# A change to a kernel

A Trainium2 kernel in raw Bass. Each change is traced through the code before it is run; then its result is given, and at the end why.

## The inputs

From the reference program:

~~~python
D_MODEL = 1024
BATCH = 1
SEQ = 256
DEPTH = 2
CHUNK = 64
Q_BLOCK = 128
N_EVEN = (DEPTH + 1) // 2
N_ODD = DEPTH // 2
DN_ALPHA = (2.0 * DEPTH) ** 0.25
DN_BETA = (8.0 * DEPTH) ** -0.25
LN_EPS = 1e-5
RMS_EPS = 1e-6
GLA_HEADS = 4
GLA_DK = 64
GLA_DV = 128
GLA_GATE_RANK = 16
GLA_TAU = 16.0
GLA_QK = GLA_HEADS * GLA_DK
GLA_V = GLA_HEADS * GLA_DV
GLA_SPLITS = (GLA_QK, GLA_QK, GLA_V, GLA_V, GLA_GATE_RANK)
GLA_IN = sum(GLA_SPLITS)
GLA_OFFSETS = tuple(int(o) for o in np.cumsum(GLA_SPLITS)[:-1])
RW_HEADS = 8
RW_N = 64
RW_W = RW_HEADS * RW_N
RW_DECAY_RANK = 64
RW_A_RANK = 64
RW_GATE_RANK = 160
RW_GN_EPS = 64e-5
RW_SPLITS = (RW_W, RW_W, RW_W, RW_DECAY_RANK, RW_A_RANK, RW_GATE_RANK)
RW_IN = sum(RW_SPLITS)
RW_OFFSETS = tuple(int(o) for o in np.cumsum(RW_SPLITS)[:-1])
EVEN_IN = GLA_IN + RW_IN
EVEN_MIX = GLA_V + RW_W
MLA_HEADS = 16
MLA_NOPE = 64
MLA_ROPE = 32
MLA_V = 64
MLA_Q_RANK = 768
MLA_KV_RANK = 256
MLA_MIX = MLA_HEADS * MLA_V
DEPTH_2 = 1
def setup_inputs(seed=0):
    out = dict(first_inputs(seed))
    for name, value in second_inputs(seed + 1).items():
        if name != "x":
            out[name + "_2"] = value
    return out
def setup_inputs(seed=0):
    import zlib
    import numpy as np
    out = dict(_drawn_inputs(seed))
    spreads = {}
    factors = {'gla_gate_w2': 4.094,
     'gla_gate_b': 8.0,
     'gla_norm_g': 8.0,
     'rwkv_w2': 3.735,
     'rwkv_a0': 8.0,
     'rwkv_k_k': 8.0,
     'rwkv_k_a': 8.0,
     'rwkv_r_k': 4.03,
     'rwkv_ln_g': 8.0,
     'rwkv_ln_b': 8.0,
     'mla_q_norm_g': 8.0,
     'mla_kv_norm_g': 8.0,
     'sinks_2': 8.0,
     'b1_2': 6.953,
     'b2_2': 8.0}
    for name, (base, spread) in spreads.items():
        noise = np.random.default_rng([zlib.crc32(name.encode()), seed]).standard_normal(out[name].shape)
        drawn = base * np.exp(spread * noise) if base else spread * noise
        out[name] = __import__('jax').numpy.asarray(drawn.astype(out[name].dtype))
    for name, factor in factors.items():
        out[name] = (out[name] * factor).astype(out[name].dtype)
    return out
~~~

## The kernel

This version passes the check below. Parts that the changes do not touch are left out, as marked.

~~~python
from contextlib import ExitStack
import numpy as np
import concourse.bass as bass
from concourse import mybir
P = 128
S = 256
D = 1024
F32 = mybir.dt.float32
F32R = mybir.dt.float32r
I32 = mybir.dt.int32
ALU = mybir.AluOpType
ACT = mybir.ActivationFunctionType
# ... lines 13 to 61 left out
    def wait_ge(self, *_):
        return self
    def then_inc(self, *_):
        return self
# ... lines 66 to 93 left out
    def dma_start(self, *_, **__):
        return self
class Book:
    def __init__(self, make):
        self.make, self.sems, self.count, self.steps = make, {}, {}, {}
    def up(self, name, *steps, by=1):
        if name not in self.sems:
            self.sems[name] = self.make(name)
        self.count[name] = self.count.get(name, 0) + by
        for step in steps:
            assert self.sealed or step not in self.steps or step == "rows", step
            self.steps[step] = (name, self.count[name])
        return self.sems[name], by
    def at(self, step):
        name, value = self.steps[step] if self.sealed else self.steps.get(step, (None, 1))
        return self.sems.get(name), value
# ... lines 110 to 113 left out
        self.sealed, self.count = True, {}
# ... lines 115 to 120 left out
        before = self.held.get(i)
# ... lines 122 to 127 left out
def program(nc, a):
    ctx = ExitStack()
    with ctx:
# ... lines 131 to 133 left out
        up, at, now = book.up, book.at, book.now
# ... lines 135 to 140 left out
        XH = sb("XH", [P, 8, S], F32R)
        XL = sb("XL", [P, 8, S], F32R)
        XT = (XH, XL)
        TF = sb("TF", [P, 2, 512])
        CST = sb("CST", [P, WIDE])
        VEC = sb("VEC", [P, 2, P])
# ... lines 147 to 202 left out
        def plan_piece(piece):
            j, k0 = piece // 4, 2 * (piece % 4)
            place_of["ada", piece] = len(pieces)
# ... lines 206 to 245 left out
        order = {i: n for n, i in enumerate(weights)}
# ... lines 247 to 261 left out
        def ahead(tag, k, on=True):
# ... lines 263 to 293 left out
        def sp_piece(e, i):
            if i >= NRAW:
                e.wait_ge(*at(("raw free", i - NRAW)))
            e.dma_start(raw(i), pieces[i][0]).then_inc(*up(f"ring{i % NRAW}", ("raw", i), by=16))
# ... lines 298 to 322 left out
        def pe_rows(e, tag, kc, n, xT, xready, bias=None, between=None):
# ... lines 324 to 329 left out
            for k0 in range(0, kc, per):
# ... lines 331 to 336 left out
                for t in range(2):
                    for j, (o, m) in enumerate(parts):
# ... lines 339 to 341 left out
                        for c in range(k0, k1):
                            if (t, j) == (0, 0) and (c == k0 or c % 2 == 0):
                                e.wait_ge(*at(xready(c // 2)))
                            k = mm3(e, b, cut(xT, ALL, c, slice(t * P, t * P + P)),
                                    cut(hilo, ALL, c - k0, slice(o, o + m)), c == 0, c == kc - 1 and bias is None)
                        if k1 == kc and bias is not None:
                            k = e.matmul(b, ones1, bias[0:1, o:o + m], start=False, stop=True)
# ... lines 349 to 375 left out
        def dve_halves(e, tag, dst, c_n):
            for c in range(0, c_n, 2):
# ... lines 378 to 380 left out
                e.tensor_tensor(lo, flat_bank(use), hi.bitcast(F32), ALU.subtract).then_inc(
                    *up("rest", ("xt", use), ("free", use)))
        def tf_half(v):
            return TF[:, v, :].rearrange("p (c t) -> p c t", c=2)
        def act_scaled(e, tag, dst, scale, shift, before, tf_before):
            for c in range(2, 8, 4):
                use = (tag, c // 2)
                e.wait_ge(*at(("full", use)))
                step = tf_before if c == 2 else ("xt", (tag, c // 2 - 2))
                if step is not None:
                    e.wait_ge(*at(step))
                for i in range(2):
                    x, y = ps(use)[:, i * 256:i * 256 + 256], TF[:, 1, i * 256:i * 256 + 256]
                    if shift is None:
                        k = e.activation(y, x, ACT.Copy, scale=scale(c + i))
                    else:
                        k = e.activation(y, x, ACT.Identity, bias=shift(c + i), scale=scale(c + i))
                k.then_inc(*up("first", ("scaled", use), ("free", use)))
                for v in range(2):
                    use = (tag, c // 2 - 1 + v)
                    e.wait_ge(*at(("scaled", use)))
                    if c == 2 and v == 0:
                        for step in before:
                            e.wait_ge(*at(step))
                    e.activation(dst[0][:, c - 2 + 2 * v:c + 2 * v, :], tf_half(v), ACT.Copy).then_inc(
                        *up("first", ("first", use)))
        def dve_scaled(e, tag, dst, scale, shift, tf_before):
            for c in range(0, 8, 4):
                use = (tag, c // 2)
                e.wait_ge(*at(("full", use)))
                step = tf_before if c == 0 else ("xt", (tag, c // 2 - 2))
                if step is not None:
                    e.wait_ge(*at(step))
                for i in range(2):
                    x, y = ps(use)[:, i * 256:i * 256 + 256], TF[:, 0, i * 256:i * 256 + 256]
                    if shift is None:
                        k = e.tensor_scalar(y, x, scale(c + i), None, ALU.mult)
                    else:
                        k = e.tensor_scalar(y, x, scale(c + i), shift(c + i), ALU.mult, ALU.add)
                k.then_inc(*up("rest", ("scaled", use), ("free", use)))
                for v in range(2):
                    use = (tag, c // 2 + v)
                    hi, lo = (x[:, c + 2 * v:c + 2 * v + 2, :] for x in dst)
                    e.wait_ge(*at(("first", use)))
                    e.tensor_tensor(lo, tf_half(v), hi.bitcast(F32), ALU.subtract).then_inc(
                        *up("rest", ("xt", use)))
        def xt_step(tag):
            return lambda c: ("xt", (tag, c))
# ... lines 429 to 450 left out
        def act_residual(e, i):
            for t in range(2):
                rs, off_ = STAT[:, t, 14:15], STAT[:, t, 15:16]
                e.wait_ge(*at(("moments", i, t)))
                e.activation(rs, STAT[:, t, 13:14], ACT.Sqrt, bias=eps_ln, scale=1.0).then_inc(
# ... lines 456 to 458 left out
                e.activation(x, x, ACT.Identity, bias=off_, scale=rs).then_inc(*up("root", ("xn act", i, t)))
# ... lines 460 to 465 left out
        def pool_gain_rows(e, i):
            g = a["ln_g"].rearrange("a b d -> (a b) d")[i:i + 1, :]
            b = a["ln_b"].rearrange("a b d -> (a b) d")[i:i + 1, :]
            e.dma_start(GB[:, 0, :], g.to_broadcast([P, D])).then_inc(*up("gains", by=16))
            e.dma_start(GB[:, 1, :], b.to_broadcast([P, D])).then_inc(*up("gains", ("gains", i), by=16))
# ... lines 471 to 485 left out
        def act_norm(e, i, tf_before):
            act_scaled(e, f"n{i}", XT, ln_scale(i), ln_shift(i), [xt_free[f"n{i}"]], tf_before)
        def dve_norm(e, i, tf_before):
            dve_scaled(e, f"n{i}", XT, ln_scale(i), ln_shift(i), tf_before)
# ... lines 490 to 546 left out
        def bc(name):
            return cst(name).unsqueeze(1).to_broadcast([P, 4, P])
# ... lines 549 to 554 left out
        def sp_start(e):
# ... lines 556 to 558 left out
            def rows_of(half, r, src, n):
                full = n // P
                if full:
                    e.dma_start(VR[r:r + full, half, :], src[:, 0:full * P].rearrange("a (r p) -> (a r) p", p=P)
                                ).then_inc(*up("rows", by=16))
                if n % P:
                    e.dma_start(VR[r + full:r + full + 1, half, 0:n % P], src[:, full * P:n]
                                ).then_inc(*up("rows", by=16))
# ... lines 567 to 569 left out
            e.dma_start(VR[14:15, 0, 96:128], a["rwkv_mu"][:, 1792:1824]).then_inc(*up("rows", by=16))
            rows_of(0, 27, a["rwkv_r_k"].rearrange("a h n -> a (h n)"), 512)
            e.dma_start(VR[31:63, 0, :], a["ln_g"].rearrange("a b (r p) -> (a b r) p", p=P)).then_inc(*up("rows", by=16))
            e.dma_start(VR[63:95, 0, :], a["ln_b"].rearrange("a b (r p) -> (a b r) p", p=P)).then_inc(*up("rows", by=16))
# ... lines 574 to 577 left out
            e.dma_start(VR[80:112, 1, :], a["norm_gains_2"].rearrange("a b (r p) -> (a b r) p", p=P)
                        ).then_inc(*up("rows", by=16))
            e.dma_start(VR[112:120, 1, :], a["c_2"].rearrange("a (r p) -> (a r) p", p=P)
                        ).then_inc(*up("rows", "rows", by=16))
            e.dma_start(CST[:, P:], a["consts"][:, P:]).then_inc(*up("consts", "consts", by=16))
            e.dma_start(GW2[0:16, :], a["gla_gate_w2"][0]).then_inc(*up("even", by=16))
            e.dma_start(W2A2[0:64, :], a["rwkv_w2"][0]).then_inc(*up("even", by=16))
            e.dma_start(W2A2[64:128, :], a["rwkv_a2"][0]).then_inc(*up("even", by=16))
            e.dma_start(G2[:, 0, :], a["rwkv_g2"][0, 0:128, :]).then_inc(*up("even", by=16))
            e.dma_start(G2[96:128, 1, :], a["rwkv_g2"][0, 128:160, :]).then_inc(*up("even", by=16))
            e.dma_start(LNG, a["rwkv_ln_g"].to_broadcast([P, 512])).then_inc(*up("even", by=16))
            e.dma_start(LNB, a["rwkv_ln_b"].to_broadcast([P, 512])).then_inc(*up("even", by=16))
            e.dma_start(GNG, a["gla_norm_g"].to_broadcast([P, 128])).then_inc(*up("even", by=16))
            e.dma_start(RW0[0:1, 0:512], a["rwkv_w0"]).then_inc(*up("even", by=16))
            e.dma_start(RW0[0:1, 512:768], a["gla_gate_b"]).then_inc(*up("even", "even", by=16))
# ... lines 593 to 605 left out
        def act_start(e):
            e.dma_start(X, a["x"].rearrange("b (t p) d -> p (b t) d", p=P)).then_inc(*up("x", "x", by=16))
            e.dma_start(CST[:, 0:P], a["consts"][:, 0:P]).then_inc(*up("ident", "ident", by=16))
            act_split(e, weights[0])
            act_halves(e, "x0", XT, 8, [])
        def dve_start(e):
            dve_split(e, weights[0])
            dve_halves(e, "x0", XT, 8)
# ... lines 614 to 625 left out
        def pe_shift(e, i0, n):
            pe_columns(e, f"rw{i0}", n, XT, xt_step("x0"))
# ... lines 628 to 693 left out
        def act_gates(e):
# ... lines 695 to 700 left out
            for i in range(4):
# ... lines 702 to 704 left out
                e.activation(AA[:, i, :], ps(("a", i))[:, 0:256], ACT.Sigmoid, bias=vec(0, 23 + i)).then_inc(
# ... lines 706 to 855 left out
        def act_turns(e):
# ... lines 857 to 862 left out
            for t in range(2):
# ... lines 864 to 869 left out
                e.activation(e_, e_, ACT.Ln, bias=one_col).then_inc(*up("low", ("ln", t)))
# ... lines 871 to 949 left out
        def dve_bonus(e, t):
# ... lines 951 to 954 left out
            e.tensor_tensor(BON[:, t].rearrange("p (h n) -> p h n", h=8), VT[:, t, :].rearrange("p (h n) -> p h n", h=8),
                            SML[:, 8 + 8 * t:16 + 8 * t].unsqueeze(2).to_broadcast([P, 8, 64]), ALU.mult
# ... lines 957 to 1031 left out
        def dve_chunk(e, step):
# ... lines 1033 to 1042 left out
            elif step == 3:
                e.wait_ge(*at(("full", "s0")))
                for j in range(2):
                    pr = slice(64 * j, 64 * j + 64)
                    e.tensor_tensor(S0[pr, :, :],
                                    ps("s0")[pr, :].rearrange("p (i v) -> p i v", i=4)[:, :, 64 * j:64 * j + 64],
                                    SML[pr, 0:4].unsqueeze(2).to_broadcast([64, 4, 64]), ALU.mult).then_inc(
# ... lines 1050 to 1061 left out
        def b8(v):
            return v.unsqueeze(2).to_broadcast([P, 8, 64])
        def dve_group_norm(e, t):
# ... lines 1065 to 1075 left out
            e.tensor_reduce(va, tm, AX, ALU.add).then_inc(*up("gn", ("spread", t)))
# ... lines 1077 to 1084 left out
        def act_group_norm(e, t):
            va = SML[:, 40 + 16 * t:48 + 16 * t]
            e.wait_ge(*at(("spread", t)))
            e.activation(va, va, ACT.Sqrt, bias=eps_gn, scale=1.0 / 64).then_inc(*up("levels", ("gn root", t)))
# ... lines 1089 to 1145 left out
        def dve_gla_products(e, lv):
            for j in range(2):
                use = ("gp", lv, j)
                e.wait_ge(*at(("full", use)))
                if lv < 7:
                    name = "ident" if lv < 0 else f"lvl{lv}"
                    mask = cst(name).bitcast(I32).unsqueeze(1).to_broadcast([P, 4, P])
# ... lines 1153 to 1161 left out
        def pool_gla_gate(e):
            for t in range(2):
# ... lines 1164 to 1166 left out
                e.tensor_tensor(gg, gg, GNG.unsqueeze(1).to_broadcast([P, 4, P]), ALU.mult).then_inc(
# ... lines 1168 to 1209 left out
        def pe_mix(e):
# ... lines 1211 to 1225 left out
            pe_rows(e, "mix", 8, 1024, OT, lambda c: ("xt", ("tob", c)) if c < 2 else ("xt", ("toa", c - 2)),
                    between={4: lambda e: pe_transposed(e, "toa", O, 4, lambda t: [("on", t)])})
        def act_mix(e):
# ... lines 1229 to 1232 left out
            for t in range(2):
# ... lines 1234 to 1244 left out
                e.activation(ss, ss, ACT.Sqrt, bias=eps_rms, scale=1.0 / 128).then_inc(*up("levels", ("ss", t)))
# ... lines 1246 to 1250 left out
        def dve_mix(e):
# ... lines 1252 to 1254 left out
            for t in range(2):
# ... lines 1256 to 1261 left out
                e.tensor_tensor(o, ps(("oa", t)).rearrange("p (h n) -> p h n", h=4),
                                ss.unsqueeze(2).to_broadcast([P, 4, P]), ALU.mult).then_inc(*up("gn", ("free", ("oa", t))))
# ... lines 1264 to 1279 left out
        def pool_modulation_start(e, layer):
            e.wait_ge(*at(("full", (f"n{2 * layer}", 3))))
            j = 2 + 3 * layer
            e.dma_start(G12[:, layer, :], a["b_ada_2"][:, 1024 * j:1024 * j + 1024].to_broadcast([P, D])
                        ).then_inc(*up(f"ada{layer}", by=16))
            e.dma_start(GN, a["norm_gains_2"][0, 1 + 2 * layer:2 + 2 * layer, :].to_broadcast([P, D])
                        ).then_inc(*up(f"ada{layer}", ("gate rows", layer), by=16))
        def dve_modulation_piece(e, piece, i):
# ... lines 1288 to 1294 left out
            for c in range(2):
                if k0 + c == 0:
                    k = e.tensor_scalar(acc, w[:, c, :], CSL[:, 0:1], None, ALU.mult)
                else:
                    e.wait_ge(*now("ada"))
                    k = e.scalar_tensor_tensor(acc, w[:, c, :], CSL[:, k0 + c:k0 + c + 1], acc, ALU.mult, ALU.add)
                steps = [("raw free", i)] if c else []
                if c and k0 == 6:
                    steps.append(("ada", j))
                k.then_inc(*up("ada", *steps))
        def pe_modulation_column(e, j):
            acc = ACCA[:, j % 2, :]
            if j in (2, 5):
                for o in (0, 512):
                    b = bank(e, ("mod", j, o))
                    e.wait_ge(*at(("ada", j)))
# ... lines 1311 to 1314 left out
            e.wait_ge(*at(("ada", j)))
# ... lines 1316 to 1318 left out
        def dve_modulation_column(e, j):
            if j in (2, 5):
                g = G12[:, j // 3, :]
                for o in (0, 512):
# ... lines 1323 to 1326 left out
                    e.tensor_tensor(g[:, o:o + 512], ps(use), g[:, o:o + 512], ALU.add).then_inc(*up("ada", ("free", use)))
                    e.wait_ge(*now("ada"))
                    e.tensor_tensor(g[:, o:o + 512], g[:, o:o + 512], GN[:, o:o + 512], ALU.mult).then_inc(
                        *up("ada", ("gate", j // 3, o)))
# ... lines 1331 to 1334 left out
            if j in (1, 4):
                k.then_inc(*up("ada", ("free", use)))
                e.wait_ge(*now("ada"))
                e.scalar_tensor_tensor(MOD[:, 8 * j:8 * j + 8], MOD[:, 8 * j:8 * j + 8], 1.0,
                                       VEC[:, 1, 80 + 16 * (j // 3):88 + 16 * (j // 3)], ALU.add, ALU.mult).then_inc(
                    *up("ada", ("mod in", j)))
            else:
                k.then_inc(*up("ada", ("free", use), ("mod in", j)))
        HT = halves(0, 22, 256)
        UP = XN[:, 0, :].rearrange("p (a b) -> p a b", a=2)
        def pe_ffn(e, layer, i, along=None):
            for j in range(0, 22, 2):
                if along and j in along:
                    along[j](e)
                if j == 14:
                    pe_modulation_column(e, 3 * layer)
                for g in range(2):
                    tag = ("gu", layer, j, g)
                    w = place_of[tag, 0]
                    hilo = split(w)
                    b = bank(e, tag)
                    e.wait_ge(*at(("lo", w)))
                    for h in range(2):
                        for c in range(8):
                            if (j, g, h) == (0, 0, 0) and c % 2 == 0:
                                e.wait_ge(*at(("xt", (f"n{i - 1}", c // 2))))
                            k = mm3(e, b[:, 256 * h:256 * h + 256], cut(hilo, ALL, c, slice(h * P, h * P + P)),
                                    cut(XT, ALL, c), c == 0, c == 7)
                    k.then_inc(*up("products", ("used", w), ("full", tag)))
            pe_rows(e, ("down", layer), 22, 1024, HT, lambda c: ("ht", layer, 2 * c),
                    between={6: lambda e: pe_modulation_column(e, 3 * layer + 1),
                             20: lambda e: pe_modulation_column(e, 3 * layer + 2)})
            pe_norm(e, i) if i < 3 else None
# ... lines 1368 to 1387 left out
        def dve_ffn(e, layer, i, along=None):
            for j in range(0, 22, 2):
                if along and j in along:
                    along[j](e)
                if j == 14:
                    dve_modulation_column(e, 3 * layer)
                u = UP[:, (j // 2) % 2, :]
                for g in range(2):
                    dve_split(e, ahead(("gu", layer, j, g), 0))
                tag = ("gu", layer, j, 1)
                hi, lo = (x[:, j:j + 2, :].rearrange("p c t -> p (c t)") for x in HT)
                e.wait_ge(*at(("full", tag)))
                e.wait_ge(*at(("silu", layer, j)))
                e.tensor_tensor(u, ps(tag), u, ALU.mult).then_inc(*up("swiglu", ("h", layer, j), ("free", tag)))
                e.wait_ge(*at(("h first", layer, j)))
                e.tensor_tensor(lo, u, hi.bitcast(F32), ALU.subtract).then_inc(*up("swiglu", ("ht", layer, j)))
            for k0 in range(0, 22, 2):
                if k0 in (6, 20):
                    dve_modulation_column(e, 3 * layer + (1 if k0 == 6 else 2))
                dve_split(e, ahead(("down", layer), k0, k0 < 20))
            dve_residual(e, ("down", layer), i, x_after(i - 1))
# ... lines 1409 to 1414 left out
        carve.off += 4096
        MK = carve(384)
        PS_ = carve(2)
        FR = carve(16)
        CS = carve(2, 2, 16)
        RT = carve(2, 4, 16)
        ST_MLA = carve(256)
        CQ = carve(2, 1056)
        R2 = carve(2, 2, 256)
        assert carve.off <= SPLITS - 2096
        QK = [place(ct + 512 * i, 512) for i in range(4)]
        PR_MLA = [place(ct + 2048 + 512 * i, 2, 256) for i in range(2)] + [
            XN[:, i // 2, 512 * (i % 2):512 * (i % 2) + 512].rearrange("p (a b) -> p a b", a=2) for i in range(4)]
        PX_MLA = place(ct + 3072, 2, 512)
        def h16(x):
            return x.rearrange("p (h n) -> p h n", h=16)
        def pool_mla_start(e):
            for step in x_after(1):
                e.wait_ge(*at(step))
            e.wait_ge(*at(("used", place_of[("down", 0), 20])))
            e.dma_start(MK, a["mla_mask"]).then_inc(*up("odd", by=16))
            e.dma_start(FR, a["rope_freq"]).then_inc(*up("odd", "odd", by=16))
            e.dma_start(PI_, a["positions"].rearrange("b (t p) -> p (b t)", p=P), allow_slow_non_contiguous=True
                        ).then_inc(*up("pos", "positions", by=16))
        def pe_mla_projections(e):
            pe_rows(e, "min", 8, 1024, XT, xt_step("n1"))
# ... lines 1441 to 1446 stand in the diff
            for k0 in range(0, 8, 2):
                act_split(e, ahead("min", k0, k0 < 6))
            for t in range(2):
                e.wait_ge(*at(("full", ("min", t, 1))))
                e.activation(CQ[:, t, 512:1024], ps(("min", t, 1)), ACT.Copy).then_inc(
                    *up("mla", ("p", t, 512), ("free", ("min", t, 1))))
            act_split(e, ahead("mpe", 0))
            for t in range(2):
                for j, n in enumerate((768, 256)):
                    acc = ST_MLA[:, 2 * t + j:2 * t + j + 1]
                    e.wait_ge(*at(("cq sum", t, j)))
                    e.activation(acc, acc, ACT.Sqrt, bias=eps_rms, scale=1.0 / n).then_inc(*up("mla", ("cq root", t, j)))
            act_scaled(e, "cq", CT, lambda c: vec(0, 95 + c), None, [], ("xt", ("n1", 3)))
            for t in range(2):
                n_, ang = RT[:, t, 1, :], RT[:, t, 0, :]
                e.wait_ge(*at(("angle", t)))
                e.activation(CS[:, t, 1, :], ang, ACT.Sin).then_inc(*up("mla"))
                e.activation(n_, ang, ACT.Sin, scale=0.5).then_inc(*up("mla", ("sine", t)))
            for k0 in range(6):
                act_split(e, ahead("mqb", k0, k0 < 5))
            for t in range(2):
                for j in range(3):
                    use = ("mqb", t, j)
                    e.wait_ge(*at(("full", use)))
                    e.activation(QQ[:, t, 512 * j:512 * j + 512], ps(use), ACT.Copy, scale=MLA_SCALE).then_inc(
                        *up("mla", ("free", use), *([("q", t)] if j == 2 else [])))
# ... lines 1473 to 1483 left out
        def dve_rope(e, x, t, n):
            pr = x.rearrange("p h (i two) -> p h i two", two=2)
            x1, x2 = pr[:, :, :, 0], pr[:, :, :, 1]
            cos = CS[:, t, 0, :].unsqueeze(1).to_broadcast([P, n, 16])
            sin = CS[:, t, 1, :].unsqueeze(1).to_broadcast([P, n, 16])
# ... lines 1489 to 1526 left out
        def dve_mla_projections(e):
            for k0 in range(0, 8, 2):
                dve_split(e, ahead("min", k0, k0 < 6))
            for t in range(2):
                e.wait_ge(*at(("full", ("min", t, 0))))
                e.tensor_copy(CQ[:, t, 0:512], ps(("min", t, 0))).then_inc(*up("cq", ("p", t, 0), ("free", ("min", t, 0))))
            dve_split(e, ahead("mpe", 0))
            for t in range(2):
                e.wait_ge(*at(("full", ("mpe", t, 0))))
                e.tensor_copy(CQ[:, t, 1024:1056], ps(("mpe", t, 0))[:, 0:32]).then_inc(
                    *up("cq", ("p", t, 1024), ("free", ("mpe", t, 0))))
            for t in range(2):
                e.wait_ge(*at(("p", t, 512)))
                for j, (lo, n) in enumerate(((0, 768), (768, 256))):
                    acc = ST_MLA[:, 2 * t + j:2 * t + j + 1]
                    c = CQ[:, t, lo:lo + n]
                    e.wait_ge(*now("cq"))
                    e.tensor_tensor_reduce(QQ[:, t, lo:lo + n], c, c, 1.0, 0.0, ALU.mult, ALU.add, acc).then_inc(
                        *up("cq", ("cq sum", t, j)))
                    e.wait_ge(*at(("cq root", t, j)))
                    e.reciprocal(acc, acc).then_inc(*up("cq"))
                    e.wait_ge(*now("cq"))
                    e.tensor_scalar(c, c, acc, None, ALU.mult).then_inc(*up("cq", *([("cq", t)] if j else [])))
            dve_scaled(e, "cq", CT, lambda c: vec(0, 95 + c), None, ("xt", ("n1", 2)))
            dve_angles(e)
            for k0 in range(6):
                dve_split(e, ahead("mqb", k0, k0 < 5))
            for t in range(2):
                e.wait_ge(*at(("q", t)))
                dve_rope(e, h16(QQ[:, t, :])[:, :, 64:96], t, 16).then_inc(*up("rope", ("qr", t)))
                kp = CQ[:, t, 1024:1056].unsqueeze(1)
                dve_rope(e, kp, t, 1).then_inc(*up("rope"))
# ... lines 1559 to 1564 stand in the diff
        class Attention:
            def __init__(self, tag, q_of, k_of, v_of, mask_of, q_ready, v_ready, pr, px, st, sink, mask_ready, out,
                         heads=False):
                self.tag, self.q_of, self.k_of, self.v_of, self.mask_of = tag, q_of, k_of, v_of, mask_of
                self.q_ready, self.v_ready, self.pr, self.px, self.sink = q_ready, v_ready, pr, px, sink
                self.mx, self.su, self.nm, self.rs = (st[:, 16 + 32 * i:48 + 32 * i] for i in range(4))
                self.mask_ready, self.out, self.heads = mask_ready, out, heads
        def pe_turn_head(e, h):
            if h > 15:
                return
            b = bank(e, ("hd", h))
            for j, src in enumerate((QQ, KF)):
                for t in range(2):
                    if h == 0:
                        e.wait_ge(*at(("kr" if j else "qr", t)))
                        if j:
                            e.wait_ge(*at(("kv", t)))
                    k = e.transpose(b[0:96, 256 * j + t * P:256 * j + t * P + P], src[:, t, 96 * h:96 * h + 96], ident)
            k.then_inc(*up("turned", ("full", ("hd", h))))
        def turn_head_out(e, h, k):
            return k.then_inc(*up("hd_dve" if h % 2 else "hd_act", ("hd", h), ("free", ("hd", h))))
        def wait_turned_head(e, h):
            e.wait_ge(*at(("full", ("hd", h))))
            if h < 4:
                e.wait_ge(*at(("used", place_of["mkv1", 0])))
            else:
# ... lines 1591 to 1639 left out
        def act_attend(e, A):
# ... lines 1641 to 1644 left out
            for i in range(n + 8):
# ... lines 1646 to 1657 left out
                if i < n:
# ... lines 1659 to 1661 left out
                    k = e.activation(A.pr[i % 6][:, 1, 0:nk], A.pr[i % 6][:, 0, 0:nk], ACT.Exp,
                                     bias=A.nm[:, i:i + 1], accum_out=A.su[:, i:i + 1])
                    if A.sink is not None and h >= 8:
                        k = e.activation(A.rs[:, i:i + 1], A.sink[:, h - 8:h - 7], ACT.Exp, bias=A.nm[:, i:i + 1])
# ... lines 1666 to 1705 left out
                        e.wait_ge(*at(("full", (A.tag, "turn", i - 6))))
                    e.tensor_tensor_reduce(A.pr[i % 6][:, 0, 0:nk], ps(use)[:, 0:nk], A.mask_of(h, t), 1.0, NEG,
                                           ALU.add, ALU.max, mx).then_inc(*up("weights", (A.tag, "mx", i), ("free", use)))
                    next(old, None)
                    if A.sink is not None and h >= 8:
                        e.wait_ge(*at((A.tag, "mx", i)))
                        e.tensor_tensor(mx, mx, A.sink[:, h - 8:h - 7], ALU.max).then_inc(*up("weights"))
                        e.wait_ge(*now("weights"))
                    next(old, None)
                    e.wait_ge(*at((A.tag, "mx", i)))
                    e.tensor_scalar(nm, mx, -1.0, None, ALU.mult).then_inc(*up("weights", (A.tag, "max", i)))
                for _ in old:
                    pass
                g = leaving(i)[1]
                if g is not None:
                    use = (A.tag, "o", g)
                    hi, lo = (x[:, 2 * g:2 * g + 2, :] for x in A.out)
                    e.wait_ge(*at((A.tag, "out", g)))
                    e.tensor_tensor(lo, flat_bank(use), hi.bitcast(F32), ALU.subtract).then_inc(
                        *up("weights", (A.tag, "att", g), ("free", use)))
        MLA = Attention(
            "mla", lambda h, t: QK[h % 4][0:96, t * P:t * P + P], lambda h, nk: QK[h % 4][0:96, 256:256 + nk],
            lambda h, j: V2[:, j, 64 * h:64 * h + 64], lambda h, t: MK[:, 128 * t:128 + 256 * t],
            lambda h, t: [("hd", h)], lambda h: [], PR_MLA, PX_MLA, ST_MLA, None, ["odd"], XT, heads=True)
        BIAS = place(13320, 16, 256)
# ... lines 1731 to 1750 stand in the diff
            e.wait_ge(*at("bias in"))
            e.matmul(b[0:16, 0:384], RB[0:32, :], HOT[0:32, :], start=True, stop=True).then_inc(
                *up("gates", ("full", "bias")))
# ... lines 1754 to 1760 stand in the diff
            for t in range(2):
                for step in xn_ready(3)(t):
                    e.wait_ge(*at(step))
                e.tensor_tensor(X[:, t, c], XN[:, t, c], GB[:, 0, c], ALU.mult).then_inc(*up(name))
                e.wait_ge(*now(name))
                e.tensor_tensor(X[:, t, c], X[:, t, c], GB[:, 1, c], ALU.add).then_inc(*up(name, (name, t)))
        def x_third(t):
            return [("x3 dve", t), ("x3 pool", t)]
        def x_gated(t):
            return [("x gated", 0, t)]
        def act_rms(e, k, t, x_ready):
            acc, c = STAT[:, t, 0:1], 512 * t
            if t == 0:
                for step in x_ready(t):
                    e.wait_ge(*at(step))
                e.activation(XN[:, t, :], X[:, t, :], ACT.Square, accum_out=acc).then_inc(*up("rms"))
                e.wait_ge(*now("rms"))
            else:
                e.wait_ge(*at(("square", k)))
            e.activation(acc, acc, ACT.Sqrt, bias=eps_rms, scale=1.0 / D).then_inc(*up("rms", ("rms root", k, t)))
            e.wait_ge(*at(("rms", k, t)))
            e.activation(XN[:, t, c:], X[:, t, c:], ACT.Copy, scale=acc).then_inc(*up("rms", ("m act", k, t)))
        def dve_rms(e, k, t, x_ready):
            acc = STAT[:, t, 0:1]
            if t:
# ... lines 1786 to 1796 left out
        def mod_scale(k):
            return lambda c: MOD[:, 24 * k + 8 + c:24 * k + 9 + c]
        def mod_shift(k):
            return lambda c: MOD[:, 24 * k + c:24 * k + c + 1]
        mods = [("mod in", j) for j in (0, 1, 3, 4)]
# ... lines 1802 to 1806 left out
        PR_2 = carve(6, 2, 256)
        PX_2 = carve(2, 512)
        ST_2 = carve(256)
        assert carve.off <= 13320
        def pe_in2(e):
            pe_columns(e, "in2", 14, XT, xt_step("m0"))
# ... lines 1813 to 1819 left out
            pe_rows(e, "va2", 8, 512, XT, xt_step("m0"))
# ... lines 1821 to 1834 left out
            e.activation(KBT[:, 1, :], ps("swap")[:, 0:256], ACT.Copy).then_inc(*up("q2", "swapped", ("free", "swap")))
            e.wait_ge(*at(("full", "vb")))
            e.activation(VA[:, :, 512:640], ps("vb")[:, 0:256].rearrange("p (t n) -> p t n", t=2), ACT.Copy).then_inc(
                *up("q2", "vb", ("free", "vb")))
            for k0 in range(0, 8, 4):
                act_split(e, ahead("va2", k0, k0 < 4))
            for t in range(2):
                use = ("va2", t, 0)
                e.wait_ge(*at(("full", use)))
                e.activation(VA[:, t, 0:512], ps(use), ACT.Copy).then_inc(*up("q2", ("va", t), ("free", use)))
        def dve_in2(e):
            for i in range(0, 14, 2):
                dve_split(e, ahead("in2", i))
            for k0 in range(0, 8, 4):
                dve_split(e, ahead("va2", k0, k0 < 4))
        def q2(h, t):
            return QA[head(h), h // 2 if h < 8 else 8 + (h - 8) // 2, t * P:t * P + P]
        def k2(h, nk):
            if h < 8:
                return QA[head(h), 4 + h // 2, 0:nk]
            return KBT[head(h), 0 if (h - 8) // 4 == h % 2 else 1, 0:nk]
        def v2(h, j):
            if h < 8:
                return VA[:, j, 64 * h:64 * h + 64]
            g = (h - 8) // 4
            return VA[:, j, 512 + 64 * g:576 + 64 * g]
# ... lines 1861 to 1867 stand in the diff
                    use = (tag, t, j)
                    e.wait_ge(*at(("full", use)))
                    if (t, j) != (0, 0):
                        e.wait_ge(*now("rms"))
                    e.activation(GB[:, 1, 0:512], ps(use), ACT.Square, accum_out=STAT[:, t, 2 + j:3 + j]).then_inc(
                        *up("rms", ("sq", k, t, j)))
                acc = STAT[:, t, 2:3]
                e.wait_ge(*at(("sum", k, t)))
                e.activation(acc, acc, ACT.Sqrt, bias=eps_rms, scale=1.0 / D).then_inc(*up("rms", ("gate root", k, t)))
                if k == 0:
                    act_rms(e, 1, t, x_gated)
        def dve_gated(e, tag, k):
            for t in range(2):
                acc = STAT[:, t, 2:3]
                for j, o in enumerate((0, 512)):
                    use = (tag, t, j)
                    e.wait_ge(*at(("sq", k, t, j)))
                    if t == 0:
                        e.wait_ge(*at(("gate", k, o)))
                    e.tensor_tensor(XN[:, t, o:o + 512], ps(use), G12[:, k, o:o + 512], ALU.mult).then_inc(
                        *up("gated", ("free", use)))
                e.tensor_tensor(acc, acc, STAT[:, t, 3:4], ALU.add).then_inc(*up("gated", ("sum", k, t)))
                e.wait_ge(*at(("gate root", k, t)))
                e.reciprocal(acc, acc).then_inc(*up("gated"))
                e.wait_ge(*now("gated"))
                e.scalar_tensor_tensor(X[:, t, :], XN[:, t, :], acc, X[:, t, :], ALU.mult, ALU.add).then_inc(
# ... lines 1894 to 1900 left out
        def pool_b2(e):
            e.wait_ge(*at(("x3 dve", 1)))
            e.wait_ge(*at(("x3 pool", 1)))
            e.dma_start(BT2[0:1, :], a["b2_2"]).then_inc(*up("b2", "b2", by=16))
        def act_w1(e):
            for i in range(0, 32, 2):
# ... lines 1907 to 1914 left out
                for j in range(2):
                    k = e.activation(x[:, 256 * j:256 * j + 256], ps(use)[:, 256 * j:256 * j + 256], ACT.Relu,
                                     bias=VEC[:, 1, i + j:i + j + 1])
# ... lines 1918 to 1930 left out
        def pe_w1_w2(e):
            pe_columns(e, "w1", 32, XT, xt_step("m1"))
            e.wait_ge(*at("b2"))
            pe_rows(e, "w2", 32, 1024, HT2, lambda c: ("ht2", 2 * c), bias=BT2)
        def split_rest(split_, e, tag, kc, per):
            for k0 in range(0, kc, per):
                split_(e, ahead(tag, k0, k0 + per < kc))
        out = a["out"].rearrange("b (t p) d -> p (b t) d", p=P)
        def sp_store(e):
            for t in range(2):
                e.wait_ge(*at(("x gated", 1, t)))
                e.dma_start(out[:, t, :], X[:, t, :]).then_inc(*up("out", ("out", t), by=16))
            e.wait_ge(*at(("out", 1)))
        def tensor(e):
            pe_start(e)
            pe_shift(e, 12, 3)
            pe_shift(e, 4, 4)
            pe_gates(e)
            pe_shift(e, 0, 4)
            pe_decay(e)
            pe_shift(e, 8, 4)
            pe_columns(e, "glr", 1, XT, xt_step("x0"))
            pe_columns(e, "qk", 4, XT, xt_step("x0"))
            pe_rows(e, "vg", 8, 1024, XT, xt_step("x0"))
            pe_turns(e)
            pe_mats(e)
            pe_inverse(e)
            pe_recurrences(e)
            pe_mix(e)
            pe_norm(e, 0)
            pe_ffn(e, 0, 1)
            pe_mla_projections(e)
# ... lines 1963 to 1969 stand in the diff
            pe_rows(e, "out2", 8, 1024, XT, lambda c: ("swa", "att", c))
            pe_transposed(e, "m1", XN, 8, m_ready(1))
            pe_w1_w2(e)
        def scalar(e):
            done["hi"] = 0
            act_start(e)
            act_shift(e, 12, 3)
            act_low_rank(e)
            act_shift(e, 4, 4)
            act_gates(e)
            act_shift(e, 0, 4)
            act_decay(e)
            act_shift(e, 8, 4)
            act_glr(e)
            act_qk(e)
            act_vg(e)
            act_turns(e)
            act_inverse(e)
            act_recurrences(e)
            act_mix(e)
            act_residual(e, 0)
            act_norm(e, 0, None)
            act_ffn(e, 0, 1)
            act_norm(e, 1, ("xt", ("n0", 3)))
            act_mla_projections(e)
# ... lines 1995 to 2005 stand in the diff
            act_gated(e, "out2", 0)
            act_scaled(e, "m1", XT, mod_scale(1), mod_shift(1), [xt_free["m1"]], ("xt", ("m0", 3)))
            act_w1(e)
            split_rest(act_split, e, "w2", 32, 2)
            act_gated(e, "w2", 1)
        def vector(e):
            done["lo"] = 0
            dve_start(e)
            dve_shift(e, 12, 3)
            dve_shift(e, 4, 4)
            dve_gates(e)
            dve_shift(e, 0, 4, lambda i: dve_unit_key(e, i))
            dve_shift(e, 8, 4, lambda i: dve_unit_key(e, i + 2))
            dve_split(e, ahead("glr", 0))
            dve_qk(e)
            dve_vg(e)
            dve_turns(e)
            dve_mats(e)
            dve_inverse(e)
            dve_recurrences(e)
            dve_mix(e)
            dve_residual(e, "mix", 0, ["x"])
            dve_norm(e, 0, None)
            dve_ffn(e, 0, 1)
            dve_norm(e, 1, ("xt", ("n0", 2)))
            dve_mla_projections(e)
# ... lines 2032 to 2044 stand in the diff
            dve_gated(e, "out2", 0)
            dve_scaled(e, "m1", XT, mod_scale(1), mod_shift(1), ("xt", ("m0", 2)))
            dve_w1(e)
            split_rest(dve_split, e, "w2", 32, 2)
            dve_gated(e, "w2", 1)
        def gpsimd(e):
            pool_start(e)
            for i in range(4):
                pool_operands(e, i)
            pool_rkm(e)
            pool_inverse(e)
            pool_recurrences(e)
            pool_first_gains(e)
            pool_affine(e, 0)
# ... lines 2059 to 2068 stand in the diff
            sp_start(e)
            for i in range(NRAW, len(pieces)):
                sp_piece(e, i)
            sp_store(e)
        xt_free = {"n0": ("used", place_of["vg", 6]), "n1": ("used", place_of[("gu", 0, 20, 1), 0]),
                   "n2": ("used", place_of["mout", 6]), "m0": ("used", place_of[("gu", 1, 20, 1), 0]),
                   "m1": ("used", place_of["out2", 6])}
        for reading in (tensor, scalar, vector, gpsimd, sync):
            reading(Pencil())
        book.second()
        banks.second()
        block = ctx.enter_context(nc.Block())
        block.tensor(tensor)
        block.scalar(scalar)
        block.vector(vector)
        block.gpsimd(gpsimd)
        block.sync(sync)
_INS = ["x", "positions", "even_w_in", "gla_gate_w2", "gla_gate_b", "gla_norm_g", "rwkv_mu", "rwkv_w0", "rwkv_w2",
        "rwkv_a0", "rwkv_a2", "rwkv_g2", "rwkv_k_k", "rwkv_k_a", "rwkv_r_k", "rwkv_ln_g", "rwkv_ln_b", "even_w_out",
        "mla_w_in", "mla_q_norm_g", "mla_w_q_b", "mla_kv_norm_g", "mla_w_kv_b", "mla_w_out", "ffn_w_gate_up",
        "ffn_w_down", "ln_g", "ln_b", "c_2", "w_in_2", "w_out_2", "sinks_2", "rel_bias_2", "w_ada_2", "b_ada_2",
        "norm_gains_2", "w1_2", "b1_2", "w2_2", "b2_2"]
def kernel(**inputs):
    import numpy as _np
    import concourse.bacc as _bacc
    from concourse import mybir as _mybir
# ... lines 2095 to 2098 left out
    given.update(consts=constants(), bucket_hot=hot, bucket_mask=mask, mla_mask=mla_mask(), rope_freq=rope_rows())
    arrays, aps = {}, {}
    for name, x in given.items():
        arrays[f"in_{name}_dram"] = x
        aps[name] = nc.dram_tensor(f"in_{name}_dram", x.shape, _mybir.dt.from_np(x.dtype), kind="ExternalInput").ap()
    aps["out"] = nc.dram_tensor("out_0_dram", (1, S, D), _mybir.dt.float32, kind="ExternalOutput").ap()
# ... lines 2105 to 2107 left out
~~~

## The check

Each version is built for the chip and then run in the instruction-level simulator with its race detector on. The run must end, and the outputs must be finite and agree with the reference within bounds. A version can fail by a data race, a semaphore race, a deadlock, NaN or inf, wrong values, a read of memory that it has not written, or a refusal by the build. The simulator fills memory that was never written with NaN and refuses most reads of bytes that still belong to an earlier tile. The race detector takes semaphore waits and drains, with what follows from them, as order. Queue order serves between TensorE's matmuls and transposes, except in the row-tile case below; on another engine it does not order a compute instruction's write after an earlier compute instruction's read, whatever the distance. It also counts as data races, when nothing orders them, two engines on one PSUM bank and 32-partition quadrant, reads included; two matmuls from different row tiles of one tiling mode into one bank and quadrant; and two Pool instructions in which different Q7 cores both read or both write the same 16 partitions, the cores being counted from each operand's start partition. A wait on an engine's compute instruction covers its earlier compute instructions. Most reads of SBUF or PSUM bytes last written under another tensor's name are refused, padding included.

## Change 1, to the kernel above

~~~diff
--- before.py
+++ after.py
@@ -1441,6 +1441,7 @@
             pe_rows(e, "mpe", 8, 32, XT, xt_step("n1"))
             pe_transposed(e, "cq", CQ, 8, lambda t: [("cq", t)])
             pe_rows(e, "mqb", 6, 1536, CT, xt_step("cq"))
+            pe_bias(e)
             for half in range(2):
                 pe_rows(e, f"mkv{half}", 2, 1024, cut(CT, ALL, slice(6, 8)), lambda c: ("xt", ("cq", 3)))
         def act_mla_projections(e):
@@ -1559,6 +1560,7 @@
                 e.wait_ge(*now("rope"))
                 e.tensor_copy(h16(KF[:, t, :])[:, :, 64:96], kp.to_broadcast([P, 16, 32])).then_inc(
                     *up("rope", ("kr", t)))
+            dve_bias(e)
             for half in range(2):
                 dve_split(e, ahead(f"mkv{half}", 0))
         items = [(t, h) for h in range(16) for t in range(2)]
@@ -1731,20 +1733,21 @@
         SNK = place(13320 + 4096, 8)
         RB, HOT, MKV = TF[:, 1, 384:400], TF[:, 0, 0:384], TF[:, 1, 0:384]
         assert 13320 + 4104 <= SPLITS - 2096
-        scratch = nc.dram_tensor("scratch", [16, P, 384], F32, kind="Internal").ap()
+        scratch = nc.dram_tensor("scratch", [16, 384], F32, kind="Internal").ap()
         def pool_bias_loads(e):
-            e.wait_ge(*at(("xt", ("n2", 3))))
-            e.wait_ge(*at(("xt", ("n2", 2))))
+            e.wait_ge(*at(("xt", ("cq", 3))))
+            e.wait_ge(*at(("xt", ("cq", 2))))
             e.dma_start(RB[0:32, :], a["rel_bias_2"]).then_inc(*up("bias_in", by=16))
             e.dma_start(HOT[0:32, :], a["bucket_hot"]).then_inc(*up("bias_in", by=16))
-            e.dma_start(MKV[0:16, :], a["bucket_mask"]).then_inc(*up("bias_in", by=16))
-            e.dma_start(SNK, a["sinks_2"].to_broadcast([P, 8])).then_inc(*up("bias_in", "bias in", by=16))
+            e.dma_start(MKV[0:16, :], a["bucket_mask"]).then_inc(*up("bias_in", "bias in", by=16))
         def pool_bias_spread(e):
             e.wait_ge(*at("bias row"))
-            e.dma_start(scratch, MKV[0:16, :].unsqueeze(1).to_broadcast([16, P, 384])).then_inc(
-                *up("spread", "spread out", by=16))
+            e.dma_start(scratch, MKV[0:16, :]).then_inc(*up("spread", "spread out", by=16))
+            for t in range(2):
+                e.wait_ge(*at(("kr", t)))
+            e.dma_start(SNK, a["sinks_2"].to_broadcast([P, 8])).then_inc(*up("sinks", "sinks", by=16))
             e.wait_ge(*at("spread out"))
-            e.dma_start(BIAS, bass.AP(scratch.tensor, scratch.offset + 127, [[383, 128], [384 * P, 16], [1, 256]])
+            e.dma_start(BIAS, bass.AP(scratch.tensor, scratch.offset + 127, [[-1, 128], [384, 16], [1, 256]])
                         ).then_inc(*up("spread", "bias", by=16))
         def pe_bias(e):
             b = bank(e, "bias")
@@ -1754,7 +1757,7 @@
         def dve_bias(e):
             e.wait_ge(*at(("full", "bias")))
             e.tensor_tensor(MKV[0:16, :], ps("bias")[0:16, 0:384], MKV[0:16, :], ALU.add).then_inc(
-                *up("ada", "bias row", ("free", "bias")))
+                *up("bias", "bias row", ("free", "bias")))
         CUT = 704
         def affine_part(e, name, c):
             e.wait_ge(*at(("gains", 3)))
@@ -1861,7 +1864,7 @@
         SWA = Attention("swa", q2, k2, v2, lambda h, t: BIAS[:, h, 128 * (1 - t):256],
                         lambda h, t: [("q2", 12), "swapped"] if (h, t) == (0, 0) else [],
                         lambda h: [("va", 1), "vb"] if h == 0 else [],
-                        [PR_2[:, i] for i in range(6)], PX_2, ST_2, SNK, ["bias", "bias in"], XT)
+                        [PR_2[:, i] for i in range(6)], PX_2, ST_2, SNK, ["bias", "sinks"], XT)
         def act_gated(e, tag, k):
             for t in range(2):
                 for j in range(2):
@@ -1963,7 +1966,7 @@
             pe_attend(e, MLA)
             pe_rows(e, "mout", 8, 1024, XT, lambda c: ("mla", "att", c))
             pe_norm(e, 2)
-            pe_ffn(e, 1, 3, {8: pe_bias})
+            pe_ffn(e, 1, 3)
             pe_transposed(e, "m0", XN, 8, m_ready(0))
             pe_in2(e)
             pe_attend(e, SWA)
@@ -1995,11 +1998,11 @@
             act_attend(e, MLA)
             split_rest(act_split, e, "mout", 8, 2)
             act_residual(e, 2)
-            act_norm(e, 2, ("xt", ("cq", 3)))
+            act_norm(e, 2, "spread out")
             act_ffn(e, 1, 3)
             for t in range(2):
                 act_rms(e, 0, t, x_third)
-            act_scaled(e, "m0", XT, mod_scale(0), mod_shift(0), [xt_free["m0"]] + mods, "bias")
+            act_scaled(e, "m0", XT, mod_scale(0), mod_shift(0), [xt_free["m0"]] + mods, ("xt", ("n2", 3)))
             act_in2(e)
             act_attend(e, SWA)
             split_rest(act_split, e, "out2", 8, 2)
@@ -2032,13 +2035,13 @@
             dve_attend(e, MLA)
             split_rest(dve_split, e, "mout", 8, 2)
             dve_residual(e, "mout", 2, x_after(1))
-            dve_norm(e, 2, ("xt", ("cq", 2)))
-            dve_ffn(e, 1, 3, {8: dve_bias})
+            dve_norm(e, 2, "spread out")
+            dve_ffn(e, 1, 3)
             affine_part(e, "x3 dve", slice(0, CUT))
             for t in range(2):
                 dve_rms(e, 0, t, x_third)
             e.wait_ge(*at(("mod in", 3)))
-            dve_scaled(e, "m0", XT, mod_scale(0), mod_shift(0), "bias")
+            dve_scaled(e, "m0", XT, mod_scale(0), mod_shift(0), ("xt", ("n2", 2)))
             dve_in2(e)
             dve_attend(e, SWA)
             split_rest(dve_split, e, "out2", 8, 2)
@@ -2059,10 +2062,10 @@
             pool_modulation_start(e, 0)
             pool_affine(e, 1)
             pool_mla_start(e)
+            pool_bias_loads(e)
+            pool_bias_spread(e)
             pool_affine(e, 2)
             pool_modulation_start(e, 1)
-            pool_bias_loads(e)
-            pool_bias_spread(e)
             affine_part(e, "x3 pool", slice(CUT, D))
             pool_b2(e)
         def sync(e):
~~~

### Trace

1. The hunks in order.
- PE: `pe_bias(e)` goes between `mqb` and `mkv0`, taking one PSUM bank and semaphore `gates`.
- DVE: `dve_bias(e)` goes after the `kr` copies and before the `mkv` splits.
- DRAM `scratch` shrinks from [16, P, 384] to [16, 384].
- Pool loads: waits change from `n2` 3/2 to `cq` 3/2. Three DMAs remain on `bias_in`, and `SNK` moves to its own semaphore `sinks`.
- Pool spread: a plain store, two `kr` waits, the `SNK` load, then a read with partition step -1.
- `dve_bias` increments `bias` instead of `ada`.
- SWA mask_ready becomes `["bias", "sinks"]`.
- The `along` entries are removed from both FFN calls.
- TF guards: `n2` now waits for `"spread out"`. `m0` now waits for `n2` 3 on ACT and `n2` 2 on DVE.
- Pool order: loads and spread now precede `pool_affine(e, 2)`.

2. Index arithmetic. The old address is 127 + 383p + 49152h + s. Since 383p = 384p - p, that is head h, replica row p, column 127 - p + s. The new address is 127 - p + 384h + s, which is row h, column 127 - p + s. At p=0, s=255 the column is 382. At p=127, s=0 it is 0. At h=15 the maximum is 5760 + 382 = 6142, below 6144. All replicas were equal, so the values match and no row is left. The store is [16, 384] to [16, 384], so every word read has been written.

3. Is the negative step a legal DMA operand? It is on the DRAM side, in the outer dimension, with contiguous 256-element runs and no accumulate. The source runs overlap, which the Trainium skill's DMA rules permit for a source. The destination names each word once. 128 × 16 = 2048 runs over 16 engines give about 128 descriptors each. The Trainium skill does not say whether a DMA may step backwards in DRAM. The lowest address named is 0, so a bounds test that handles signs accepts it. A builder check on sign is unseen and stays as the residual risk.

4. TF before the loads. `RB` and `MKV` lie in `TF[:, 1]`, `HOT` in `TF[:, 0]`. For `cq`, `act_scaled` writes `TF[:, 1]` at c=2 and 6, and `dve_scaled` writes `TF[:, 0]` at c=0 and 4. The last readers are ACT's copies for uses 2 and 3 (`first`) and DVE's subtracts for uses 2 and 3 (`xt`). DVE waits on each `first` before its subtract, so `("xt", ("cq", 3))` covers both engines. Pool waits for it before the first load. Between `cq` and `n2` the printed lines show no other use of TF: rope uses CS and R2, attention uses PR, PX, QK and ST. The old `n2` guard, `cq` 3, also points to an idle TF there.

5. TF after the bias. `pe_bias` waits for `"bias in"` = 48, the full count of three DMAs, so RB, HOT and MKV have landed. DVE waits for `full bias`, hence transitively for the MKV load, adds in place, and raises `bias row`. Pool waits for that and stores MKV. ACT's first write to `TF[:, 1]` in `n2` and DVE's first to `TF[:, 0]` both wait for `spread out`. That covers the store's read of MKV and, through the chain, the PE reads of RB and HOT.

6. TF at `m0`. ACT overwrites `TF[:, 1]`; the last other-engine reader is DVE's `xt n2,3`, the guard given. DVE overwrites `TF[:, 0]`; its ACT reader was waited through `first`, and its own last subtract is `xt n2,2`. The first `m0` writes are therefore ordered. No bias data remains in TF then.

7. Semaphores. `spread` goes to 16 for `spread out` and 32 for `bias`. The second DMA is issued only after Pool's wait for 16, so no increment of it can help meet ≥16. `sinks` reaches 16 once. `bias_in` is waited only at its total. `bias` is incremented by DVE alone. `gates` gets the PE increment earlier; whether another engine uses it is not printed, and counts are rebuilt in the Pencil pass in program order. The old `ada` increment leaves, and its named waits are rebuilt the same way.

8. Does BIAS overwrite live MLA data? BIAS is words 13320 to 17416, SNK 17416 to 17424. From MK onward: 384 + 2 + 16 + 64 + 128 + 256 = 850 words up to the end of ST_MLA, then CQ 2112 and R2 1024. Lines 1409 to 1414 are left out. If QQ (3072), KF (3072) and V2 (2048) come first, `ct` is 8192, MK starts at 12288, ST_MLA ends at 13138, CQ ends at 15250 and R2 at 16274. Then MK and ST_MLA, live through attention, lie below 13320. Only CQ and R2 overlap BIAS. That base is inferred from shapes, not printed.

9. Are CQ and R2 dead by `kr`? The last CQ reader shown is `e.tensor_copy(h16(KF...)), kp...)` with `("kr", t)`, and R2 serves as rope scratch before it. ACT's CQ writes were waited by DVE through `("p", t, 512)`. PE's transposes of CQ precede `full cq`, `first` and `xt`. Pool waits for both `kr` before SNK, and in program order BIAS comes later. Later DVE work, `dve_bias` and the `mkv` splits, touches neither. This is the riskiest new access, and `e.wait_ge(*at(("kr", t)))` closes it.

10. BIAS survival. It must last from MLA attention through FFN 1 to SWA. Attention uses QK, PR and PX in the ct region or XN. HT is `halves(0, 22, 256)`, 2 × 5632 = 11264 words. The second part asserts `carve.off <= 13320`. Nothing printed writes BIAS again before SWA reads it.

11. PSUM and cycles. Before `bias` come min 4, mpe 2, cq 4, mqb 6 bank uses; eight back in a rotation is a `cq` use, already freed by its scaling. PE then waits for Pool's loads, which need only `cq` xt. DVE reaches `dve_bias` after q, which ACT supplies from `mqb`. PE's bias matmul does not need DVE's `mkv` split. Pool waits for `bias row` and `kr`, both DVE. `pool_affine(e, 2)` comes after attention's result, so its delay blocks no earlier work. ACT in `n2` waits for a store finished independently of `n2`. No cycle appears. The matmul has its own bank, so the 32-row tile meets no other row tile there.

12. SWA readiness. DVE and ACT read SNK from h ≥ 8, and DVE reads BIAS from h = 0. mask_ready names both DMAs, replacing `"bias in"`, which no longer covers SNK. The line that waits on it is left out, but MLA uses the same field for `odd`.

13. Weighing. Values, TF reuse, counts and BIAS reuse all close on printed lines, apart from the carve base, the other arena placements that are left out and the builder's view of a -1 DRAM step. The riskiest new access is the early BIAS write over CQ, held by the `kr` waits. The forecast is a pass, with an operand refusal or an overlap with MLA state as the remaining risks.

Verdict before the run: it passes the check (chance of passing: 77 in 100).

### Result

The version was refused by the build.

~~~text
ValueError: I-11461: neuron-cc cannot compile the DMA traced at kernel.py:1750. Its source access pattern on scratch is [[-1, 128], [384, 16], [1, 256]] ([step, count] in elements, after Bass reshaped it to match the other side), starting at element 127. Dim 0 has a step of -1, and only a later dim may step backwards through DRAM. Issue one DMA for each step of dim 0, or copy in forward order and reorder afterwards (a matmul with a flipped identity reverses the partitions of finite values).
  line 2109, in kernel: r = _run(nc, [arrays], core_ids=[0])
~~~

## Trying a fix

The build refuses the last load of `pool_bias_spread`: its source on `scratch` is [[-1, 128], [384, 16], [1, 256]] from element 127. Dim 0, matched to the 128 partitions of `BIAS`, steps by -1; only a later dim may step backwards. Step 3 left this sign check as a risk. The change removed all replicas, whereas the old step of 383 moved one replica forward and one column back. A repair must supply column 127 - p + s with a positive dim 0 step. Sixteen replicas serve eight loads of 16 partitions: partition 16g + r reads replica r from column 127 - 16g - r. This keeps the scratch small and the early schedule, without 128 loads or a matmul flip. No other printed DMA steps dim 0 backwards.

~~~diff
--- before.py
+++ after.py
@@ -1734,5 +1734,5 @@
         RB, HOT, MKV = TF[:, 1, 384:400], TF[:, 0, 0:384], TF[:, 1, 0:384]
         assert 13320 + 4104 <= SPLITS - 2096
-        scratch = nc.dram_tensor("scratch", [16, 384], F32, kind="Internal").ap()
+        scratch = nc.dram_tensor("scratch", [16, 16, 384], F32, kind="Internal").ap()
         def pool_bias_loads(e):
             e.wait_ge(*at(("xt", ("cq", 3))))
@@ -1743,11 +1743,14 @@
         def pool_bias_spread(e):
             e.wait_ge(*at("bias row"))
-            e.dma_start(scratch, MKV[0:16, :]).then_inc(*up("spread", "spread out", by=16))
+            e.dma_start(scratch, MKV[0:16, :].unsqueeze(1).to_broadcast([16, 16, 384])).then_inc(
+                *up("spread", "spread out", by=16))
             for t in range(2):
                 e.wait_ge(*at(("kr", t)))
             e.dma_start(SNK, a["sinks_2"].to_broadcast([P, 8])).then_inc(*up("sinks", "sinks", by=16))
             e.wait_ge(*at("spread out"))
-            e.dma_start(BIAS, bass.AP(scratch.tensor, scratch.offset + 127, [[-1, 128], [384, 16], [1, 256]])
-                        ).then_inc(*up("spread", "bias", by=16))
+            for g in range(8):
+                e.dma_start(BIAS[16 * g:16 * g + 16, :, :],
+                            bass.AP(scratch.tensor, scratch.offset + 127 - 16 * g, [[383, 16], [384 * 16, 16], [1, 256]])
+                            ).then_inc(*up("spread", *(["bias"] if g == 7 else []), by=16))
         def pe_bias(e):
             b = bank(e, "bias")
~~~

Dim 0 now steps by 383. The highest element is 98287 of 98304, and every replica is written before Pool's wait for `spread out`. The eight loads fill disjoint partitions; `bias` becomes the full count, 144. Their increments follow the wait for 16, so they cannot satisfy `spread out` early. The remaining risk is a second fault that the refusal hid, chiefly `BIAS` over MLA state, because the carve base is not printed. Chance of passing: 82 in 100.

The patched version passed the check.

The run confirms that a forward step of 383 over sixteen replicas is accepted and gives right values; the patched version was not run on a chip. The patch cures the fault for the check and adds no wait. It gives up the single-row `scratch` and the single load: 98304 words instead of 6144, and eight loads. The early bias schedule stays.

## Why change 1 failed

The deciding rule comes from the build's message: a DMA may step backwards through DRAM only in a dim after dim 0, wherever its addresses lie. Before the change, one copy of each head's row per partition protected this load, because the skew then came from a forward step. The refusal concerns the form of the access pattern, not its bounds or its values.

On a chip. The build refuses this version, so no program exists and nothing reaches a chip.

The trace in hindsight. Step 3 is where the trace went wrong, and step 13 and the verdict followed it. Step 3 asked the right question and kept a builder check on the sign as a risk, but gave too much weight to "The lowest address named is 0, so a bounds test that handles signs accepts it". Range says nothing about whether a sign is allowed in dim 0. The printed diff offered a hint: the passing code spent 128 copies per head to turn a step of -1 into 383, a cost with little purpose if -1 were accepted. That hint should have ranked refusal first.

Step 2's arithmetic is right: both patterns select the same columns. Step 8 labels its carve base as inferred. The patched version keeps that placement and order and passed the check. It also keeps the waits of steps 7 and 11; only the count for `bias` changes, from step 7's 32 to 144, and the eight loads are still issued after Pool's wait for 16.

To carry over. For every DMA that reads or writes DRAM, check the sign of dim 0 of its access pattern, as matched to the other side, separately from its bounds, since the build allows a backward DRAM step only in a later dim. A change that replaces a replicated DRAM buffer and a positive skew step such as 383 with one row and a step of -1 is one case.
